# A change to a kernel

A Trainium2 kernel in raw Bass. Each change is traced through the code before it is run; then its result is given, and at the end why.

## The inputs

From the reference program:

~~~python
D_MODEL = 1024
BATCH = 1
SEQ = 256
DEPTH = 2
HEAD_DIM = 64
A_HEADS = D_MODEL // (4 * HEAD_DIM)
B_HEADS = D_MODEL // (2 * HEAD_DIM)
C_HEADS = D_MODEL // HEAD_DIM
A_QK = A_HEADS * 2 * HEAD_DIM
A_VW = A_HEADS * 2 * HEAD_DIM
B_W = B_HEADS * HEAD_DIM
C_W = C_HEADS * HEAD_DIM
EVEN_SPLITS = (A_QK, 2 * A_QK, 2 * A_QK + A_VW, 2 * A_QK + A_VW + B_W,
               2 * A_QK + A_VW + 2 * B_W, 2 * A_QK + A_VW + 3 * B_W)
EVEN_IN = 2 * A_QK + A_VW + 3 * B_W + B_HEADS
EVEN_OUT = A_VW + B_W
N_GROUPS = 4
N_EXPERTS = 8
TOP_K = 2
D_EXPERT = D_MODEL // 2
ROPE_THETA = 10000.0
Q_BLOCK = 128
RMS_EPS = 1e-6
FORGET_BIAS = 3.0
MAX_POS_OFFSET = 1024
kernel_name = 'hybrid_diff_fox_stickbreak_hmoe'
_drawn_inputs = setup_inputs
def setup_inputs(seed: int = 0) -> dict:
    key = jax.random.key(seed)
    ks = jax.random.split(key, 32)
    f32 = jnp.float32
    def nrm(k, shape, s):
        return jax.random.normal(k, shape, f32) * s
    n_even = (DEPTH + 1) // 2
    n_odd = DEPTH // 2
    D = D_MODEL
    positions = (jnp.arange(SEQ, dtype=jnp.int32)[None, :]
                 + jax.random.randint(ks[2], (BATCH, 1), 0, MAX_POS_OFFSET, dtype=jnp.int32))
    return {
        'x': nrm(ks[0], (BATCH, SEQ, D), 1.0),
        'c': nrm(ks[1], (BATCH, D), 1.0),
        'positions': positions,
        'mod_w': nrm(ks[3], (DEPTH, D, 6 * D), 0.5 * D ** -0.5),
        'mod_b': nrm(ks[4], (DEPTH, 6 * D), 0.02),
        'norm1_g': 1.0 + nrm(ks[5], (DEPTH, D), 0.02),
        'norm2_g': 1.0 + nrm(ks[6], (DEPTH, D), 0.02),
        'ev_w_in': nrm(ks[7], (n_even, D, EVEN_IN), D ** -0.5),
        'ev_b_f': FORGET_BIAS + nrm(ks[8], (n_even, B_HEADS), 0.5),
        'ev_qn_a': 1.0 + nrm(ks[9], (n_even, HEAD_DIM), 0.02),
        'ev_kn_a': 1.0 + nrm(ks[10], (n_even, HEAD_DIM), 0.02),
        'ev_lam': nrm(ks[11], (n_even, 4, HEAD_DIM), 0.1),
        'ev_subln_g': 1.0 + nrm(ks[12], (n_even, 2 * HEAD_DIM), 0.02),
        'ev_qn_b': 1.0 + nrm(ks[13], (n_even, HEAD_DIM), 0.02),
        'ev_kn_b': 1.0 + nrm(ks[14], (n_even, HEAD_DIM), 0.02),
        'ev_w_out': nrm(ks[15], (n_even, EVEN_OUT, D), EVEN_OUT ** -0.5),
        'od_w_in': nrm(ks[16], (n_odd, D, 3 * C_W), D ** -0.5),
        'od_w_out': nrm(ks[17], (n_odd, C_W, D), C_W ** -0.5),
        'moe_w_gr': nrm(ks[18], (DEPTH, D, N_GROUPS), D ** -0.5),
        'moe_b_gr': nrm(ks[19], (DEPTH, N_GROUPS), 0.01),
        'moe_w_er': nrm(ks[20], (DEPTH, N_GROUPS, D, N_EXPERTS), D ** -0.5),
        'moe_b_er': nrm(ks[21], (DEPTH, N_GROUPS, N_EXPERTS), 0.01),
        'moe_w1': nrm(ks[22], (DEPTH, N_GROUPS, N_EXPERTS, D, D_EXPERT), D ** -0.5),
        'moe_w3': nrm(ks[23], (DEPTH, N_GROUPS, N_EXPERTS, D, D_EXPERT), D ** -0.5),
        'moe_w2': nrm(ks[24], (DEPTH, N_GROUPS, N_EXPERTS, D_EXPERT, D), D_EXPERT ** -0.5),
    }
def setup_inputs(seed=0):
    import zlib
    import numpy as np
    out = dict(_drawn_inputs(seed))
    spreads = {}
    factors = {'norm1_g': 6.726,
     'norm2_g': 3.399,
     'ev_qn_a': 8.0,
     'ev_kn_a': 8.0,
     'ev_lam': 2.701,
     'ev_subln_g': 8.0,
     'ev_qn_b': 8.0,
     'ev_kn_b': 8.0,
     'moe_b_gr': 8.0,
     'moe_b_er': 6.251}
    for name, (base, spread) in spreads.items():
        noise = np.random.default_rng([zlib.crc32(name.encode()), seed]).standard_normal(out[name].shape)
        drawn = base * np.exp(spread * noise) if base else spread * noise
        out[name] = __import__('jax').numpy.asarray(drawn.astype(out[name].dtype))
    for name, factor in factors.items():
        out[name] = (out[name] * factor).astype(out[name].dtype)
    return out
~~~

## The kernel

This version passes the check below. Parts that the changes do not touch are left out, as marked.

~~~python
import math
from contextlib import ExitStack
import numpy as np
import concourse.bass as bass
from concourse import mybir
ALU = mybir.AluOpType
ACT = mybir.ActivationFunctionType
F32 = mybir.dt.float32
I32 = mybir.dt.int32
AX_X = mybir.AxisListType.X
P = 128
D = 1024
T = 256
TT = T // P
KC = D // P
DEPTH = 2
HD = 64
NHH = 16
GROUPS = 4
EXPERTS = 8
NE = GROUPS * EXPERTS
FE = D // 2
FC = FE // P
# ... lines 24 to 26 left out
COL = 512
RING = 6
MOD_UNITS = 6 * D // COL
# ... lines 30 to 35 stand in the diff
SCALE = HD ** -0.5
EPS = 1e-6
# ... lines 38 to 46 left out
        self.eng, self.sem, self.n, self.more = eng, sem, 0, 0
    def link(self, ins):
        self.n += 1
        ins.then_inc(self.sem, 1)
        self.eng.wait_ge(self.sem, self.n + self.more)
class Machine:
    pass
def allocate(nc, ctx):
# ... lines 55 to 57 left out
    def sem(name):
        return ctx.enter_context(nc.semaphore(name))
    m.bank = [ctx.enter_context(nc.psum_tensor(f"bank{i}", [P, COL], F32)) for i in range(8)]
# ... lines 61 to 63 left out
    m.hT = sb("hT", [P, KC, T])
    m.mod = sb("mod", [P, 6, D])
    m.g_row = sb("g_row", [P, D])
# ... lines 67 to 73 stand in the diff
    m.hidT = m.region[:, 2 * D + FE:3 * D].rearrange("p (c s) -> p c s", c=FC)
    m.silu = m.region[:, 3 * D:3 * D + FE]
# ... lines 76 to 78 left out
    m.raw = [sb(f"raw{i}", [P, COL]) for i in range(2)]
    m.normed = [sb(f"normed{i}", [P, COL]) for i in range(2)]
    m.tmp = sb("tmp", [P, COL])
    m.tmp2 = sb("tmp2", [P, COL])
    m.sc = [m.raw[i][:, 0:ATT] for i in range(2)]
    m.pr = [sb(f"pr{i}", [P, ATT]) for i in range(2)]
    m.pT = [sb(f"pT{i}", [P, ATT]) for i in range(2)]
    m.c_col = sb("c_col", [P, KC])
    m.c_act = sb("c_act", [P, KC])
    m.c_wide = sb("c_wide", [P, KC, 32])
    m.ident = sb("ident", [P, P])
    m.upper = sb("upper", [P, P])
    m.above = sb("above", [P, P])
    m.ones = sb("ones", [P, T])
# ... lines 93 to 98 stand in the diff
    m.head_row = m.h[:, 0, :].rearrange("p (h q) -> p h q", h=8)
    m.pos_i = sb("pos_i", [P, TT], I32)
    m.pos = sb("pos", [P, TT])
    m.inv = sb("inv", [P, HD // 2])
    m.ang = m.normed[0][:, 0:4 * TT * HD // 2].rearrange("p (i t e) -> p i t e", i=4, t=TT)
    m.cos = sb("cos", [P, TT, HD // 2])
# ... lines 105 to 112 stand in the diff
    m.f_t = sb("f_t", [P, 3, TT, 8])
    m.log_f = sb("log_f", [P, TT, 8])
# ... lines 115 to 133 left out
    m.rounds_f = sb("rounds_f", [P, ROUNDS])
    m.over = sb("over", [P, ROUNDS])
# ... lines 136 to 142 stand in the diff
    m.pool_step = sem("pool_step")
    names = """consts rows_ready c_act_done c_ready mod_part_copied mod_sum mod_ready sq_done var_ready rstd_done h_ready hT_turned hT_copied
# ... lines 145 to 152 stand in the diff
        for path in ("first", "more"):
            m.moe[l, path] = {n: sem(f"{n}_{path}{l}") for n in (
# ... lines 155 to 162 left out
def slot_of(unit):
    return unit % RING
# ... lines 165 to 172 left out
    which, step = divmod(u, 4)
# ... lines 174 to 179 left out
def slot_wide(m, slot):
# ... lines 181 to 196 stand in the diff
        for u in range(DENSE_UNITS):
            g = g0 + u
            if g >= RING:
                sp.wait_ge(m.ring_used, g - RING + 1)
            sp.dma_start(slot_wide(m, slot_of(g)), dense_source(l, u)).then_inc(m.ring_full[slot_of(g)], 16)
# ... lines 202 to 210 left out
        with sp.Fori(1, ROUNDS) as r:
            with sp.If(sp.value_load(m.over_i[0:1, bass.ds(r, 1)]) > 0):
                sp.wait_ge(m.ring_used, g0 + QUAD_UNITS * QUADS)
                with sp.Fori(0, QUADS) as quad:
                    n = (r - 1) * QUADS + quad
                    for u in range(QUAD_UNITS):
                        if u >= RING:
                            sp.wait_ge(s["used"], QUAD_UNITS * n + u - RING + 1)
                        sp.dma_start(slot_quad(m, u % RING), expert_unit(m, a, l, quad, u)).then_inc(
# ... lines 220 to 228 stand in the diff
    def mask(tile, pattern, mult, op, fill, base=0):
        return pool.affine_select(out=tile, in_=tile, compare_op=op, fill=fill, base=base,
                                  pattern=pattern, channel_multiplier=mult)
    pool.memset(m.ones[:, :], 1.0).then_inc(done, 1)
# ... lines 233 to 244 left out
    for lo in (0, 2 * P):
# ... lines 246 to 256 left out
    for b in range(2):
# ... lines 258 to 263 stand in the diff
            m.s["sb_masked"], 1)
CONSTS = 2 + HD // 2 + 3 + 4 + 2
def spread(ap, rows=P):
# ... lines 267 to 273 stand in the diff
    for i, n in enumerate(("ev_qn_a", "ev_kn_a", "ev_qn_b", "ev_kn_b")):
        act.dma_start(m.head_g[:, i, :], spread(a[n][0])).then_inc(got, 16)
    act.dma_start(m.sub_g[:, :], spread(a["ev_subln_g"][0])).then_inc(got, 16)
    act.dma_start(m.lam_in[:, :, :], spread(a["ev_lam"][0])).then_inc(got, 16)
    act.dma_start(m.f_b[:, :], spread(a["ev_b_f"][0])).then_inc(got, 16)
    w_in = a["ev_w_in"][0].rearrange("(p k) n -> p k n", k=KC)
    act.dma_start(m.f_w[:, :, :], w_in[:, :, IN_UNITS * COL:IN_UNITS * COL + 8]).then_inc(got, 16)
    for l in range(DEPTH):
        act.dma_start(m.r_w[:, l, :, 0:GROUPS],
                      a["moe_w_gr"][l].rearrange("(p k) g -> p k g", k=KC)).then_inc(m.got["router"], 16)
        for g in range(GROUPS):
            lo = GROUPS + EXPERTS * g
            act.dma_start(m.r_w[:, l, :, lo:lo + EXPERTS],
                          a["moe_w_er"][l, g].rearrange("(p k) e -> p k e", k=KC)).then_inc(m.got["router"], 16)
# ... lines 288 to 322 stand in the diff
            for k in range(KC):
                last = pe.transpose(bank[4 + 2 * t + k // 4][:, (k % 4) * P:(k % 4 + 1) * P],
                                    m.h[:, t, k:D:KC], m.ident[:, :])
            last.then_inc(turned, 1)
    def products(b, t, w, cols=COL):
        for k in range(KC):
            last = pe.matmul(bank[b][:, 0:cols], m.hT[:, k, t * P:(t + 1) * P], w[:, k, :],
                             start=(k == 0), stop=(k == KC - 1))
        return last
    def forget_gates():
        pe.wait_ge(m.got["small"], 16 * SMALL_LOADS)
        for t in range(TT):
            for k in range(KC):
                last = pe.matmul(bank[7][:, 8 * t:8 * t + 8], m.hT[:, k, t * P:(t + 1) * P], m.f_w[:, k, :],
                                 start=(k == 0), stop=(k == KC - 1))
        last.then_inc(s["f_out"], 1)
    def forget_sums():
# ... lines 340 to 345 left out
        pe.matmul(bank[7][:, 128:256], f0, m.upper[:, :], start=True, stop=True)
# ... lines 347 to 353 stand in the diff
            full(g0 + u)
            if i >= 4:
                pe.wait_ge(s["proj_copied"], i - 3)
            products(i % 4, t, slot_wide(m, slot_of(g0 + u))).then_inc(
# ... lines 358 to 362 left out
            if 2 <= i < 10:
# ... lines 364 to 367 left out
                for c in range(4):
                    last = pe.transpose(bank[5 + j % 2][:, c * P:(c + 1) * P],
# ... lines 370 to 376 stand in the diff
            full(g0 + u)
            if i >= 4:
                pe.wait_ge(s["proj_copied"], base + i - 3)
            w = slot_wide(m, slot_of(g0 + u))
            if u < 4:
                for c in range(2):
                    lo = (2 * half + c) * P
                    for k in range(KC):
                        last = pe.matmul(bank[i % 4][:, c * T:(c + 1) * T], w[:, k, lo:lo + P], m.hT[:, k, :],
                                         start=(k == 0), stop=(k == KC - 1))
            else:
                last = products(i % 4, half, w)
            last.then_inc(s["proj_done"] if half == 0 else m.ring_used, 1)
    def scores(l, hh):
        half, c, a = hh % 2, hh % 8 // 2, 2 * (hh // 8)
        b = bank[hh % 2]
        fox = l == 0 and hh >= 8
        if hh == 0:
            pe.wait_ge(s["proj_copied"], TT * IN_UNITS * (l + 1))
            if l == 0:
                pe.wait_ge(s["qk_copied"], 8)
# ... lines 398 to 404 stand in the diff
            last = pe.matmul(b[:, lo:lo + n], q, k, start=True, stop=not fox, skip_group_check=True)
            if fox:
                last = pe.matmul(b[:, lo:lo + n], m.head_row[64 * half:64 * half + 64, hh - 8, :],
                                 m.cum_k[64 * half:64 * half + 64, 0:n],
# ... lines 409 to 418 stand in the diff
        if l == 0 and w < 4:
            out, wide = w * 2 * HD, 2 * HD
        else:
            out, wide = ((w - 4) * HD + COL if l == 0 else w * HD), HD
        half, lo = divmod(out, COL)
        pT = m.pT[w % 2]
        o0, o1 = (bank[4 + 2 * half + t][:, lo:lo + wide] for t in range(TT))
        v0, v1 = (m.v[:, t, out:out + wide] for t in range(TT))
        pe.matmul(o0, pT[:, 0:P], v0, start=True, stop=True, skip_group_check=True)
        pe.matmul(o1, pT[:, P:2 * P], v0, start=True, stop=False, skip_group_check=True)
# ... lines 429 to 438 stand in the diff
                    pe.wait_ge(s["sb_masked"], w + 1)
# ... lines 440 to 452 stand in the diff
            for t in range(TT):
                products(2 * u + t, t, slot_wide(m, slot_of(g0 + u))).then_inc(
                    s["out_done"] if t == 0 else m.ring_used, 1)
    def route(l):
        pe.wait_ge(s["hT_copied"], 2 * TT * (2 * l + 2))
        pe.wait_ge(m.got["router"], 16 * ROUTER_LOADS)
        for t in range(TT):
            b = bank[0][:, 36 * t:36 * t + 36]
            for k in range(KC):
                pe.matmul(b, m.hT[:, k, t * P:(t + 1) * P], m.r_w[:, l, k, :], start=(k == 0), stop=False)
            last = pe.matmul(b, m.ones[0:1, 0:P], m.r_b[0:1, l, :], start=False, stop=True)
# ... lines 464 to 469 stand in the diff
        pe.matmul(bank[1][:, NE:2 * NE], m.above[:, :], m.sent[:, 1, :], start=False, stop=True)
        pe.matmul(bank[1][:, 2 * NE:3 * NE], m.ones[:, 0:P], m.sent[:, 0, :], start=True, stop=False)
        pe.matmul(bank[1][:, 2 * NE:3 * NE], m.ones[:, 0:P], m.sent[:, 1, :], start=False, stop=True).then_inc(
            s["ranked"], 1)
    def quad_of_experts(e, n, slots, landed, used):
        pe.wait_ge(e["sel_made"], 4 * n + 4)
        for k in range(KC):
            for t in range(TT):
                last = pe.matmul(bank[2 + k // 4][:, (k % 4) * P:(k % 4 + 1) * P], m.h[:, t, k:D:KC],
# ... lines 479 to 501 left out
        for c in range(FC):
# ... lines 503 to 505 left out
            for half in range(2):
                for j in range(4):
                    last = pe.matmul(bank[half][32 * j:32 * j + 32, :], m.hidT[:, c, 32 * j:32 * j + 32],
                                     w[:, j, half * COL:(half + 1) * COL], start=(c == 0), stop=(c == FC - 1),
                                     skip_group_check=True, tile_position=(0, 32 * j))
            last.then_inc(used, 1)
        pe.wait_ge(e["y_copied"], 2 * n + 2)
        for half in range(2):
            for t in range(TT):
                pe.matmul(bank[4 + 2 * half + t][:, :], m.back[:, t, :], m.y_seat[:, half * COL:(half + 1) * COL],
                          start=False, stop=False, skip_group_check=True)
# ... lines 517 to 522 stand in the diff
            quad_of_experts(e, quad, [slot_of(g0 + u) for u in range(QUAD_UNITS)], landed, m.ring_used)
        e = m.moe[l, "more"]
        pe.wait_ge(s["over_ready"], l + 1)
        with pe.Fori(1, ROUNDS) as r:
            with pe.If(pe.value_load(m.over_i[0:1, bass.ds(r, 1)]) > 0):
                with pe.Fori(0, QUADS) as quad:
                    n = (r - 1) * QUADS + quad
                    def landed_more(u):
                        pe.wait_ge(e[f"full{u % RING}"], 32 * n + (16 if u < RING else 32))
                    quad_of_experts(e, n, [u % RING for u in range(QUAD_UNITS)], landed_more, e["used"])
        pe.matmul(bank[7][:, 0:P], m.zeros[:, 0:P], m.zeros[:, 0:P], start=False, stop=True,
                  skip_group_check=True).then_inc(m.moe[l, "end"], 1)
    pe.wait_ge(s["consts"], CONSTS)
# ... lines 536 to 542 stand in the diff
        attend(l)
        turn_tokens(s["o_ready"], s["oT_turned"], l)
        project_out(l)
# ... lines 546 to 551 stand in the diff
    if l == 1:
        return hh
    return hh - 4 if hh >= 8 else hh // 2 if hh % 2 else None
def wait_item(eng, m, done, count, g, t):
    if t == 0:
        eng.wait_ge(done, count + 1)
    else:
        eng.wait_ge(m.ring_used, g + 1)
def program_scalar(act, m, a):
    s, bank = m.s, m.bank
    chain = Chain(act, m.act_step)
    def fn(out, in_, f, **kw):
        return act.activation(out, in_, f, **kw)
    def inverse_root(x, out):
        chain.link(fn(out, x, ACT.Ln))
        return fn(out, out, ACT.Exp, scale=-0.5)
    def norm(n):
# ... lines 569 to 576 left out
        if n + 1 < 2 * DEPTH:
            act.wait_ge(s["g_used"], n + 1)
            g = a["norm1_g" if n % 2 else "norm2_g"][(n + 1) // 2]
            act.dma_start(m.g_row[:, :], spread(g)).then_inc(m.got["g_row"], 16)
    def copy_turned(turned, n, copied):
        for t in range(TT):
            act.wait_ge(turned, TT * n + t + 1)
# ... lines 584 to 599 stand in the diff
                act.copy(m.raw[i % 2][:, :], bank[i % 4][:, :]).then_inc(s["proj_copied"], 1)
            else:
                lo = (u - 4) * COL
                act.copy(m.v[:, t, lo:lo + COL], bank[i % 4][:, :]).then_inc(s["proj_copied"], 1)
# ... lines 604 to 610 left out
            if 1 <= i <= 8:
# ... lines 612 to 614 left out
                act.copy(m.qk[:, j // 2, :, t * P:(t + 1) * P],
                         bank[5 + j % 2][:, :].rearrange("p (c t) -> p c t", c=4)).then_inc(s["qk_copied"], 1)
# ... lines 617 to 623 stand in the diff
            else:
# ... lines 625 to 640 stand in the diff
                    if step <= 9 and step % 2:
                        act.wait_ge(s["w_ready"], 2 * (step // 2))
                    elif step <= 9:
                        act.wait_ge(s["p_turned"], min(step // 2, 4))
                    else:
                        act.wait_ge(s["p_turned"], step - 5)
                for t, lo, n in ((0, 0, P), (1, P, T)):
                    fn(m.pr[step % 2][:, lo:lo + n], m.sc[step % 2][:, lo:lo + n], ACT.Exp, scale=SCALE,
# ... lines 649 to 677 stand in the diff
        fn(m.silu[:, :], bank[0][:, :], ACT.Silu).then_inc(e["silu_done"], 1)
        act.wait_ge(e["turned"], n + 1)
        act.copy(m.back[:, :, :], bank[3][:, 0:TT * P].rearrange("p (t s) -> p t s", t=TT)).then_inc(
# ... lines 681 to 683 left out
    def experts(l):
        with act.Fori(0, QUADS) as quad:
            quad_of_experts(l, "first", quad)
        act.wait_ge(s["over_ready"], l + 1)
# ... lines 688 to 690 left out
                    quad_of_experts(l, "more", (r - 1) * QUADS + quad)
# ... lines 692 to 707 stand in the diff
            project_even()
# ... lines 709 to 713 left out
        copy_turned(s["oT_turned"], l, s["oT_copied"])
# ... lines 715 to 720 stand in the diff
    return bass.AP(ap.tensor, ap.offset + n - 1, [list(ap.ap[0]), [-1, n]])
# ... lines 722 to 725 left out
def program_vector(dve, m):
    s, bank = m.s, m.bank
    chain = Chain(dve, m.dve_step)
    link = chain.link
    tt, ts, stt = dve.tensor_tensor, dve.tensor_scalar, dve.scalar_tensor_tensor
    def angles():
        link(dve.tensor_copy(m.pos[:, :], m.pos_i[:, :]))
        ang, r, turns, t = (m.ang[:, i] for i in (0, 1, 2, 3))
        link(tt(ang, wide(m.pos[:, :], HD // 2), each(m.inv[:, :], TT), ALU.mult))
        link(ts(turns, ang, 1.0 / (2 * math.pi), ROUNDER, ALU.mult, ALU.add))
        link(ts(turns, turns, -ROUNDER, None, ALU.add))
        for part in (TWO_PI_A, TWO_PI_B, TWO_PI_C):
            link(stt(ang, turns, -part, ang, ALU.mult, ALU.add))
        link(ts(t, ang, -1.0, None, ALU.mult))
        link(tt(t, t, ang, ALU.max))
        ts(r, t, -1.0, math.pi / 2, ALU.mult, ALU.add).then_inc(s["ang_ready"], 1)
        ts(ang, ang, PI_BELOW, -PI_BELOW, ALU.min, ALU.max).then_inc(s["ang_ready"], 1)
    def lambdas():
        link(tt(m.lam_t[:, :, :], m.lam_in[:, 0:4:2, :], m.lam_in[:, 1:4:2, :], ALU.mult))
        dve.tensor_reduce(m.lam_s[:, 0:2], m.lam_t[:, :, :], AX_X, ALU.add).then_inc(s["lam_ready"], 1)
# ... lines 746 to 761 stand in the diff
        ts(m.sq_sum[:, 0:TT], m.sq_sum[:, 0:TT], 1.0 / D, EPS, ALU.mult, ALU.add).then_inc(s["var_ready"], 1)
        dve.wait_ge(s["rstd_done"], n + 1)
        dve.wait_ge(s["g_used"], n + 1)
# ... lines 765 to 778 left out
        for lo in (0, 64):
# ... lines 780 to 785 left out
        raw, t, which = m.raw[i % 2], i % TT, i // TT
        tmp, out = m.tmp, m.normed[i % 2]
# ... lines 788 to 807 left out
        cos, sin = each(m.cos[:, t, :], 8), each(m.sin[:, t, :], 8)
# ... lines 809 to 817 left out
        sc, b = m.sc[hh % 2], bank[hh % 2]
# ... lines 819 to 834 left out
    def subtract_parts(w):
        hh = 2 * w + 1
# ... lines 837 to 839 left out
        for t, lo, n in ((0, 0, P), (1, P, T)):
            p0, p1 = m.pr[0][:, lo:lo + n], m.pr[1][:, lo:lo + n]
            link(ts(p1, p1, m.row_inv[:, hh, t:t + 1], None, ALU.mult))
            stt(p0, p0, m.row_inv[:, hh - 1, t:t + 1], p1, ALU.mult, ALU.add).then_inc(s["w_ready"], 1)
    def attend_even():
        for step in range(NHH):
# ... lines 846 to 851 stand in the diff
        for t in range(TT):
            link(dve.tensor_copy(m.h[:, t, 0:COL], bank[4 + t][:, :]))
# ... lines 854 to 861 left out
        keep = 1.0 - (0.8 - 0.6 * math.exp(-0.3 * 0))
        link(ts(m.rstd[:, :], m.rstd[:, :], keep, None, ALU.mult))
        for t in range(TT):
            o = heads(m.h[:, t, 0:COL], 4)
            link(tt(o, o, wide(m.rstd[:, 4 * t:4 * t + 4], 2 * HD), ALU.mult))
# ... lines 867 to 891 stand in the diff
                if half == 1:
                    dve.tensor_copy(m.h[:, t, COL:D], bank[6 + t][:, :]).then_inc(s["o_ready"], 1)
# ... lines 894 to 900 stand in the diff
                cols = slice(u * COL, (u + 1) * COL)
                link(tt(m.tmp[:, :], bank[2 * u + t][:, :], m.mod[:, 2, cols], ALU.mult))
                add_x(t, cols, u == OUT_UNITS - 1 and t == TT - 1)
    def add_x(t, cols, last):
        ins = tt(m.x[:, t, cols], m.x[:, t, cols], m.tmp[:, :], ALU.add)
        if last:
            ins.then_inc(s["x_added"], 1)
        else:
            link(ins)
# ... lines 910 to 914 left out
    def route(l):
# ... lines 916 to 918 left out
        tmp = rt[:, 0]
        gl = m.logit[:, :, 0:GROUPS]
        g_exp, g_hot = rt[:, 1, :, 0:GROUPS], rt[:, 2, :, 0:GROUPS]
# ... lines 922 to 927 stand in the diff
        link(dve.reciprocal(rs[:, 1, :], rs[:, 1, :]))
# ... lines 929 to 934 left out
        link(stt(tmp, hot1, FAR, e_log, ALU.mult, ALU.add))
# ... lines 936 to 941 stand in the diff
        link(dve.reciprocal(rs[:, 5, :], rs[:, 5, :]))
# ... lines 943 to 964 left out
        dve.tensor_copy(m.over_i[:, :], m.over[:, :]).then_inc(s["over_ready"], 1)
# ... lines 966 to 991 left out
    def experts(l):
        with dve.Fori(0, QUADS) as quad:
            quad_of_experts(l, "first", quad, quad, m.iota[:, 0:SEATS])
        with dve.Fori(1, ROUNDS) as r:
            with dve.If(dve.value_load(m.over_i[0:1, bass.ds(r, 1)]) > 0):
                with dve.Fori(0, QUADS) as quad:
# ... lines 998 to 1017 stand in the diff
            for i in range(8):
# ... lines 1019 to 1068 left out
~~~

## The check

Each version is built for the chip and then run in the instruction-level simulator with its race detector on. The run must end, and the outputs must be finite and agree with the reference within bounds. A version can fail by a data race, a semaphore race, a deadlock, NaN or inf, wrong values, a read of memory that it has not written, or a refusal by the build. The simulator fills memory that was never written with NaN and refuses most reads of bytes that still belong to an earlier tile.

## Change 1, to the kernel above

~~~diff
--- before.py
+++ after.py
@@ -30,6 +30,12 @@
 IN_UNITS = 6
 OUT_UNITS = D // COL
 DENSE_UNITS = MOD_UNITS + IN_UNITS + OUT_UNITS
+FIRST_MOD, LATE_MOD = 4, 10
+IN_AT = FIRST_MOD
+OUT_AT = LATE_MOD + IN_UNITS
+MOD_AT = [j if j < FIRST_MOD else j + IN_UNITS if j < LATE_MOD else j + IN_UNITS + OUT_UNITS
+          for j in range(MOD_UNITS)]
+LAG = (2, 3)
 QUAD_UNITS = 12
 LAYER_UNITS = DENSE_UNITS + QUAD_UNITS * QUADS
 ATT = P + T
@@ -67,7 +73,7 @@
     m.region = sb("region", [P, 6 * D])
     m.qk = m.region[:, 0:4 * D].rearrange("p (a c t) -> p a c t", a=4, c=4)
     m.v = m.region[:, 4 * D:6 * D].rearrange("p (t n) -> p t n", t=TT)
-    m.mod_b = m.region[0:1, :]
+    m.mod_part = [m.hT[:, 2 * i:2 * i + 2, :].rearrange("p k t -> p (k t)") for i in range(2)]
     m.seated = m.region[:, 0:D].rearrange("p (k s) -> p k s", k=KC)
     m.y_seat = m.region[:, D:2 * D]
     m.hid = m.region[:, 2 * D:2 * D + FE]
@@ -93,6 +99,7 @@
     m.quarter = sb("quarter", [P, P])
     m.zeros = sb("zeros", [1, COL])
     m.causal = sb("causal", [P, ATT])
+    m.carry = m.causal
     m.strict = sb("strict", [P, ATT])
     m.iota = sb("iota", [P, T])
     m.iota_i = m.raw[0][:, 0:T].bitcast(I32)
@@ -105,8 +112,8 @@
     m.sin = sb("sin", [P, TT, HD // 2])
     m.head_g = sb("head_g", [P, 4, HD])
     m.sub_g = sb("sub_g", [P, 2 * HD])
-    m.lam_in = m.raw[1][:, 0:4 * HD].rearrange("p (i e) -> p i e", i=4)
-    m.lam_t = m.raw[1][:, 4 * HD:6 * HD].rearrange("p (i e) -> p i e", i=2)
+    m.lam_in = m.region[:, 0:4 * HD].rearrange("p (i e) -> p i e", i=4)
+    m.lam_t = m.region[:, 4 * HD:6 * HD].rearrange("p (i e) -> p i e", i=2)
     m.lam_s = sb("lam_s", [P, 4])
     m.f_w = sb("f_w", [P, KC, 8])
     m.f_b = sb("f_b", [P, 8])
@@ -136,7 +143,7 @@
     m.over_i = sb("over_i", [P, ROUNDS], I32)
     m.ring_full = [sem(f"ring_full{i}") for i in range(RING)]
     m.ring_used = sem("ring_used")
-    m.got = {n: sem(f"got_{n}") for n in ("x", "c", "small", "mod_b", "g_row", "router")}
+    m.got = {n: sem(f"got_{n}") for n in ("x", "c", "small", "mod_b", "mod_b_gate2", "g_row", "router")}
     m.stored = sem("stored")
     m.dve_step = sem("dve_step")
     m.act_step = sem("act_step")
@@ -145,8 +152,8 @@
         proj_done proj_copied var8_ready rstd8_done qk_normed qk_turned qk_copied f_out f_abs f_exp f_ln f_ready cum_done cum_copied
         ang_ready trig_done lam_ready lam_exp
         scored sc_moved sc_ready prob_done w_ready p_turned pT_copied pv_done o_ready o_normed oT_turned oT_copied
-        out_done x_added z_read sb_soft sb_arg sb_exp sb_masked
-        routed r_shift r_exp r_gap r_gap_exp sent_ready ranked over_ready g_used"""
+        out_done x_added carry_ready sb_soft sb_arg sb_exp sb_masked
+        routed r_shift r_exp r_gap r_gap_exp sent_ready ranked over_ready g_used y_ready"""
     m.s = {n: sem(n) for n in names.split()}
     m.moe = {}
     for l in range(DEPTH):
@@ -181,16 +188,15 @@
     return m.ring[:, slot, :].rearrange("p (k n) -> p k n", k=KC)
 def program_sync(sp, m, a, out):
     sp.dma_start(m.c_col[:, :], a["c"].rearrange("b (p k) -> (b p) k", k=KC)).then_inc(m.got["c"], 16)
-    sp.dma_start(m.x[:, :, :], a["x"].rearrange("b (t p) d -> p (b t) d", p=P)).then_inc(m.got["x"], 16)
     def dense_source(l, u):
-        if u < MOD_UNITS:
-            w, n = a["mod_w"][l], u
-        elif u < MOD_UNITS + IN_UNITS:
+        if u in MOD_AT:
+            w, n = a["mod_w"][l], MOD_AT.index(u)
+        elif u >= OUT_AT:
+            w = (a["ev_w_out"] if l == 0 else a["od_w_out"])[0]
+            n = u - OUT_AT
+        else:
             w = (a["ev_w_in"] if l == 0 else a["od_w_in"])[0]
-            n = IN_ORDER[l][u - MOD_UNITS]
-        else:
-            w = (a["ev_w_out"] if l == 0 else a["od_w_out"])[0]
-            n = u - MOD_UNITS - IN_UNITS
+            n = IN_ORDER[l][u - IN_AT]
         return w.rearrange("(p k) n -> p k n", k=KC)[:, :, n * COL:(n + 1) * COL]
     for l in range(DEPTH):
         g0 = l * LAYER_UNITS
@@ -220,9 +226,13 @@
                             s[f"full{u % RING}"], 16)
                     sp.wait_ge(s["used"], QUAD_UNITS * (n + 1))
                     sp.sem_inc(s["quads"], 1)
-    sp.wait_ge(m.s["x_added"], 2 * DEPTH)
-    sp.dma_start(out.rearrange("b (t p) d -> p (b t) d", p=P), m.x[:, :, :]).then_inc(m.stored, 16)
-    sp.wait_ge(m.stored, 16)
+    rows = out.rearrange("b (t p) d -> p (b t) d", p=P)
+    for i in range(OUT_UNITS * TT):
+        half, t = divmod(i, TT)
+        cols = slice(half * COL, (half + 1) * COL)
+        sp.wait_ge(m.s["y_ready"], i + 1)
+        sp.dma_start(rows[:, t, cols], m.x[:, t, cols]).then_inc(m.stored, 16)
+    sp.wait_ge(m.stored, 16 * OUT_UNITS * TT)
 IN_ORDER = [[0, 1, 3, 4, 2, 5], [0, 2, 1, 3, 4, 5]]
 def program_pool(pool, m):
     done, step = m.s["consts"], m.pool_step
@@ -258,6 +268,11 @@
         mask(m.head_row, [[-1, 8], [0, P]], 1, ALU.not_equal, 1.0, base=-64 * b).then_inc(
             step if b == 0 else m.s["rows_ready"], 1)
         pool.wait_ge(step, 14)
+    pool.wait_ge(m.s["sc_moved"], NHH)
+    pool.memset(m.carry[:, :], 1.0).then_inc(step, 1)
+    pool.wait_ge(step, 15)
+    for lo, base in ((0, -1), (P, P - 1), (2 * P, -1)):
+        mask(m.carry[:, lo:lo + P], [[-1, P]], 1, ALU.is_gt, 0.0, base=base).then_inc(m.s["carry_ready"], 1)
     for hh in range(NHH):
         pool.wait_ge(m.s["sb_exp"], hh + 1)
         pool.tensor_tensor(m.pr[hh % 2][:, :], m.pr[hh % 2][:, :], m.strict[:, :], ALU.mult).then_inc(
@@ -267,7 +282,9 @@
     return ap.partition_broadcast(rows)
 def small_loads(act, m, a):
     got = m.got["small"]
-    act.dma_start(m.mod_b, a["mod_b"][0:1, :]).then_inc(m.got["mod_b"], 16)
+    act.dma_start(m.x[:, :, :], a["x"].rearrange("b (t p) d -> p (b t) d", p=P)).then_inc(m.got["x"], 16)
+    load_mod_b(act, m, a, 0, True)
+    load_mod_b(act, m, a, 0, False)
     act.dma_start(m.g_row[:, :], spread(a["norm1_g"][0])).then_inc(m.got["g_row"], 16)
     act.dma_start(m.pos_i[:, :], a["positions"].rearrange("b (t p) -> p (b t)", p=P),
                   allow_slow_non_contiguous=True).then_inc(got, 16)
@@ -288,35 +305,41 @@
         act.dma_start(m.r_b[0:1, l, 0:GROUPS], a["moe_b_gr"][l:l + 1, :]).then_inc(m.got["router"], 16)
         act.dma_start(m.r_b[0:1, l, GROUPS:GROUPS + NE],
                       a["moe_b_er"][l:l + 1].rearrange("a g e -> a (g e)")).then_inc(m.got["router"], 16)
+def load_mod_b(act, m, a, l, early):
+    b = a["mod_b"][l:l + 1, :].rearrange("a (r d) -> a r d", r=6)
+    if early:
+        act.dma_start(m.mod[0:1, 0:5, :], b[:, 0:5, :]).then_inc(m.got["mod_b"], 16)
+    else:
+        act.dma_start(m.mod[0:1, 5:6, :], b[:, 5:6, :]).then_inc(m.got["mod_b_gate2"], 16)
 SMALL_LOADS = 9
 ROUTER_LOADS = DEPTH * (GROUPS + 3)
 def program_tensor(pe, m):
     s, bank = m.s, m.bank
     def full(g):
         pe.wait_ge(m.ring_full[slot_of(g)], fills(g))
-    def mod_products(l):
-        for j in range(MOD_UNITS + 1):
-            if j < MOD_UNITS:
-                g = l * LAYER_UNITS + j
-                full(g)
-                if j >= 2:
-                    pe.wait_ge(s["mod_part_copied"], MOD_UNITS * l + j - 1)
-                w = slot_wide(m, slot_of(g))
-                for k in range(KC):
-                    q = 32 * (k % 4)
-                    last = pe.matmul(bank[j % 2][q:q + 32, :], m.c_wide[:, k, :], w[:, k, :],
-                                     start=(k < 4), stop=(k >= 4), skip_group_check=True, tile_position=(0, q))
-                last.then_inc(m.ring_used, 1)
-            if j >= 1:
-                i = j - 1
-                pe.wait_ge(s["mod_part_copied"], MOD_UNITS * l + i + 1)
-                if i >= 2:
-                    pe.wait_ge(s["mod_ready"], MOD_UNITS * l + i - 1)
-                if i == 0:
-                    pe.wait_ge(m.got["mod_b"], 16 * (l + 1))
-                pe.matmul(bank[2 + i % 2][:, :], m.quarter[:, :], m.raw[i % 2][:, :], start=True, stop=False)
-                pe.matmul(bank[2 + i % 2][:, :], m.ones[0:1, 0:P], m.mod_b[:, i * COL:(i + 1) * COL],
-                          start=False, stop=True).then_inc(s["mod_sum"], 1)
+    def mod_products(l, j):
+        g = l * LAYER_UNITS + MOD_AT[j]
+        full(g)
+        if j >= FIRST_MOD:
+            pe.wait_ge(s["mod_ready"], MOD_UNITS * l + j)
+        elif j >= 2:
+            pe.wait_ge(s["mod_part_copied"], MOD_UNITS * l + j - 1)
+        w = slot_wide(m, slot_of(g))
+        for k in range(KC):
+            q = 32 * (k % 4)
+            last = pe.matmul(bank[mod_bank(j)][q:q + 32, :], m.c_wide[:, k, :], w[:, k, :],
+                             start=(k < 4), stop=(k >= 4), skip_group_check=True, tile_position=(0, q))
+        last.then_inc(m.ring_used, 1)
+    def mod_sums(l, j):
+        pe.wait_ge(s["mod_part_copied"], MOD_UNITS * l + j + 1)
+        if 2 <= j < FIRST_MOD:
+            pe.wait_ge(s["mod_ready"], MOD_UNITS * l + j - 1)
+        pe.wait_ge(m.got["mod_b" if j < LATE_MOD else "mod_b_gate2"], 16 * (l + 1))
+        b = bank[mod_sum_bank(j)]
+        row, half = divmod(j, 2)
+        pe.matmul(b[:, :], m.quarter[:, :], mod_part(m, j), start=True, stop=False)
+        pe.matmul(b[:, :], m.ones[0:1, 0:P], m.mod[0:1, row, half * COL:(half + 1) * COL],
+                  start=False, stop=True).then_inc(s["mod_sum"], 1)
     def turn_tokens(ready, turned, n):
         for t in range(TT):
             pe.wait_ge(ready, TT * n + t + 1)
@@ -347,7 +370,7 @@
         pe.matmul(bank[7][:, 256:384], f0, m.ones[:, 0:P], start=True, stop=False)
         pe.matmul(bank[7][:, 256:384], f1, m.upper[:, :], start=False, stop=True).then_inc(s["cum_done"], 1)
     def project_even():
-        g0 = MOD_UNITS
+        g0 = IN_AT
         items = TT * IN_UNITS
         for i in range(items):
             u, t = divmod(i, TT)
@@ -370,7 +393,7 @@
                                         m.normed[j % 2][:, c * P:(c + 1) * P], m.ident[:, :])
                 last.then_inc(s["qk_turned"], 1)
     def project_odd():
-        g0 = LAYER_UNITS + MOD_UNITS
+        g0 = LAYER_UNITS + IN_AT
         base = TT * IN_UNITS
         for i in range(TT * IN_UNITS):
             u, half = divmod(i, 2)
@@ -398,7 +421,7 @@
                 pe.wait_ge(s["cum_copied"], 2)
                 pe.wait_ge(s["rows_ready"], 2)
         if hh >= 2:
-            pe.wait_ge(s["sc_ready"] if l == 0 else s["z_read"], hh - 1)
+            pe.wait_ge(s["sc_moved"] if l == 0 else s["sb_arg"], hh - 1)
         for t, lo, n in ((0, 0, P), (1, P, T)):
             q = m.qk[64 * half:64 * half + 64, a, c, t * P:(t + 1) * P]
             k = m.qk[64 * half:64 * half + 64, a + 1, c, 0:n]
@@ -409,10 +432,10 @@
                                  start=False, stop=True, skip_group_check=True)
         last.then_inc(s["scored"], 1)
     def turn_weights(l, w, src, n):
-        if w >= 2:
-            pe.wait_ge(s["pT_copied"], n - 1)
+        if w >= 1:
+            pe.wait_ge(s["pT_copied"], n)
         for i in range(3):
-            last = pe.transpose(bank[2 + w % 2][:, i * P:(i + 1) * P], src[:, i * P:(i + 1) * P], m.ident[:, :])
+            last = pe.transpose(bank[2][:, i * P:(i + 1) * P], src[:, i * P:(i + 1) * P], m.ident[:, :])
         last.then_inc(s["p_turned"], 1)
     def mix_values(l, w, n):
         pe.wait_ge(s["pT_copied"], n + 1)
@@ -429,10 +452,11 @@
         pe.matmul(o1, pT[:, 2 * P:3 * P], v1, start=False, stop=True, skip_group_check=True).then_inc(
             s["pv_done"], 1)
     def attend(l):
-        for step in range(NHH + 3):
+        for step in range(NHH + LAG[l] + 1):
             if step < NHH:
                 scores(l, step)
-            w = weights_of(l, step - 2)
+            hh = step - LAG[l]
+            w = weights_of(l, hh)
             if w is not None:
                 n = 12 * l + w
                 if l == 1:
@@ -440,13 +464,18 @@
                 elif w < 4:
                     pe.wait_ge(s["w_ready"], 2 * (w + 1))
                 else:
-                    pe.wait_ge(s["prob_done"], 2 * (step - 1))
-                turn_weights(l, w, m.pr[0 if l == 0 and w < 4 else (step - 2) % 2], n)
-            w = weights_of(l, step - 3)
+                    pe.wait_ge(s["prob_done"], 2 * (hh + 1))
+                turn_weights(l, w, m.pr[0 if l == 0 and w < 4 else hh % 2], n)
+            w = weights_of(l, hh - 1)
             if w is not None:
                 mix_values(l, w, 12 * l + w)
+            j, phase = between(step)
+            if phase == 0:
+                mod_products(l, j)
+            if phase == 1:
+                mod_sums(l, j)
     def project_out(l):
-        g0 = l * LAYER_UNITS + MOD_UNITS + IN_UNITS
+        g0 = l * LAYER_UNITS + OUT_AT
         pe.wait_ge(s["oT_copied"], 2 * TT * (l + 1))
         for u in range(OUT_UNITS):
             full(g0 + u)
@@ -464,6 +493,9 @@
         last.then_inc(s["routed"], 1)
         for b in range(4, 8):
             pe.matmul(bank[b][:, :], m.zeros[:, 0:P], m.zeros[:, :], start=True, stop=False, skip_group_check=True)
+        for j in range(LATE_MOD, MOD_UNITS):
+            mod_products(l, j)
+            mod_sums(l, j)
         pe.wait_ge(s["sent_ready"], l + 1)
         pe.matmul(bank[1][:, 0:NE], m.above[:, :], m.sent[:, 0, :], start=True, stop=True)
         pe.matmul(bank[1][:, NE:2 * NE], m.ones[:, 0:P], m.sent[:, 0, :], start=True, stop=False)
@@ -517,6 +549,7 @@
     def experts(l):
         g0 = l * LAYER_UNITS + DENSE_UNITS
         e = m.moe[l, "first"]
+        pe.wait_ge(s["mod_ready"], MOD_UNITS * (l + 1))
         with pe.Fori(0, QUADS) as quad:
             def landed(u):
                 pe.wait_ge(m.ring_full[slot_of(g0 + u)], fills(g0 + u) + 32 * quad)
@@ -536,7 +569,11 @@
     pe.wait_ge(m.pool_step, 12)
     pe.wait_ge(s["c_ready"], 1)
     for l in range(DEPTH):
-        mod_products(l)
+        for j in range(FIRST_MOD + 1):
+            if j < FIRST_MOD:
+                mod_products(l, j)
+            if j:
+                mod_sums(l, j - 1)
         turn_tokens(s["h_ready"], s["hT_turned"], 2 * l)
         pe.wait_ge(s["hT_copied"], 2 * TT * (2 * l + 1))
         (project_even if l == 0 else project_odd)()
@@ -546,6 +583,15 @@
         turn_tokens(s["h_ready"], s["hT_turned"], 2 * l + 1)
         route(l)
         experts(l)
+def mod_bank(j):
+    return j % 2 if j < FIRST_MOD else 3
+def mod_sum_bank(j):
+    return 2 + j % 2 if j < FIRST_MOD else 3
+def mod_part(m, j):
+    return m.mod_part[j % 2] if FIRST_MOD <= j < LATE_MOD else m.raw[j % 2][:, :]
+def between(step):
+    i, phase = divmod(step, 3)
+    return (FIRST_MOD + i, phase) if FIRST_MOD + i < LATE_MOD else (None, None)
 def weights_of(l, hh):
     if not 0 <= hh < NHH:
         return None
@@ -584,16 +630,15 @@
             for i in range(2):
                 act.copy(m.hT[:, 4 * i:4 * i + 4, t * P:(t + 1) * P],
                          bank[4 + 2 * t + i][:, :].rearrange("p (k t) -> p k t", k=4)).then_inc(copied, 1)
-    def mod(l):
-        for j in range(MOD_UNITS):
-            act.wait_ge(s["mod_sum"], MOD_UNITS * l + j + 1)
-            row, half = divmod(j, 2)
-            act.copy(m.mod[:, row, half * COL:(half + 1) * COL], bank[2 + j % 2][:, :]).then_inc(
-                s["mod_ready"], 1)
+    def mod_result(l, j):
+        act.wait_ge(s["mod_sum"], MOD_UNITS * l + j + 1)
+        row, half = divmod(j, 2)
+        act.copy(m.mod[:, row, half * COL:(half + 1) * COL], bank[mod_sum_bank(j)][:, :]).then_inc(
+            s["mod_ready"], 1)
     def project_even():
         for i in range(TT * IN_UNITS):
             u, t = divmod(i, TT)
-            wait_item(act, m, s["proj_done"], u, MOD_UNITS + u, t)
+            wait_item(act, m, s["proj_done"], u, IN_AT + u, t)
             if i < 8:
                 if i >= 2:
                     act.wait_ge(s["qk_normed"], i - 1)
@@ -617,7 +662,7 @@
     def project_odd():
         for i in range(TT * IN_UNITS):
             u, half = divmod(i, 2)
-            wait_item(act, m, s["proj_done"], IN_UNITS + u, LAYER_UNITS + MOD_UNITS + u, half)
+            wait_item(act, m, s["proj_done"], IN_UNITS + u, LAYER_UNITS + IN_AT + u, half)
             if u < 4:
                 out = m.qk[:, u, 2 * half:2 * half + 2, :]
                 act.copy(out, bank[i % 4][:, :].rearrange("p (c t) -> p c t", c=2)).then_inc(s["proj_copied"], 1)
@@ -625,16 +670,16 @@
                 lo = (u - 4) * COL
                 act.copy(m.v[:, half, lo:lo + COL], bank[i % 4][:, :]).then_inc(s["proj_copied"], 1)
     def copy_weights(l, step):
-        w = weights_of(l, step - 2)
+        w = weights_of(l, step - LAG[l])
         if w is None:
             return
         n = 12 * l + w
         act.wait_ge(s["p_turned"], n + 1)
         if w >= 2:
             act.wait_ge(s["pv_done"], n - 1)
-        act.copy(m.pT[w % 2][:, :], bank[2 + w % 2][:, 0:ATT]).then_inc(s["pT_copied"], 1)
+        act.copy(m.pT[w % 2][:, :], bank[2][:, 0:ATT]).then_inc(s["pT_copied"], 1)
     def attend_even():
-        for step in range(NHH + 2):
+        for step in range(NHH + LAG[0]):
             if step < NHH:
                 act.wait_ge(s["sc_ready"], step + 1)
                 if step >= 2:
@@ -649,29 +694,39 @@
                        bias=m.low[:, step, t:t + 1], accum_out=m.row_sum[:, step, t:t + 1]).then_inc(
                         s["prob_done"], 1)
             copy_weights(0, step)
+            j, phase = between(step)
+            if phase == 2:
+                mod_result(0, j)
     def attend_odd():
-        for step in range(NHH + 2):
+        for step in range(NHH + LAG[1]):
             if step < NHH:
                 b = step % 2
                 act.wait_ge(s["scored"], NHH + step + 1)
                 if step >= 2:
-                    act.wait_ge(s["sb_arg"], 2 * (step - 1))
+                    act.wait_ge(s["sb_arg"], step - 1)
                 chain.link(fn(m.sc[b][:, :], bank[b][:, 0:ATT], ACT.Abs, scale=SCALE))
                 chain.link(fn(m.sc[b][:, :], m.sc[b][:, :], ACT.Exp, scale=-1.0))
                 fn(m.sc[b][:, :], m.sc[b][:, :], ACT.Ln, bias=1.0).then_inc(s["sb_soft"], 1)
-                act.wait_ge(s["sb_arg"], 2 * (step + 1))
-                if step >= 2:
-                    act.wait_ge(s["p_turned"], 12 + step - 1)
-                fn(m.pr[b][:, :], m.normed[b][:, 0:ATT], ACT.Exp).then_inc(s["sb_exp"], 1)
+            hh = step - 1
+            if 0 <= hh < NHH:
+                act.wait_ge(s["sb_arg"], hh + 1)
+                if hh >= 2:
+                    act.wait_ge(s["p_turned"], 12 + hh - 1)
+                fn(m.pr[hh % 2][:, :], m.normed[hh % 2][:, 0:ATT], ACT.Exp).then_inc(s["sb_exp"], 1)
             copy_weights(1, step)
+            j, phase = between(step)
+            if phase == 2:
+                mod_result(1, j)
     def norm_heads():
         act.wait_ge(s["var8_ready"], 9)
         inverse_root(m.sq_sum[:, :], m.rstd[:, :]).then_inc(s["rstd8_done"], 1)
     def route(l):
         act.wait_ge(s["r_shift"], l + 1)
         fn(m.rt[:, 1, :, 0:GROUPS], m.rt[:, 1, :, 0:GROUPS], ACT.Exp).then_inc(s["r_exp"], 1)
+        mod_result(l, LATE_MOD)
         act.wait_ge(s["r_gap"], l + 1)
         fn(m.rs[:, 4, :], m.rs[:, 4, :], ACT.Exp).then_inc(s["r_gap_exp"], 1)
+        mod_result(l, LATE_MOD + 1)
     def quad_of_experts(l, path, n):
         e = m.moe[l, path]
         wait_used(act, m, l, path, n, 4)
@@ -692,16 +747,18 @@
     small_loads(act, m, a)
     act.wait_ge(m.got["c"], 16)
     fn(m.c_act[:, :], m.c_col[:, :], ACT.Silu).then_inc(s["c_act_done"], 1)
-    act.wait_ge(s["ang_ready"], 2)
-    fn(m.sin[:, :, :], m.ang[:, 0], ACT.Sin).then_inc(s["trig_done"], 1)
-    fn(m.cos[:, :, :], m.ang[:, 1], ACT.Sin).then_inc(s["trig_done"], 1)
-    act.wait_ge(s["lam_ready"], 1)
-    fn(m.lam_s[:, 2:4], m.lam_s[:, 0:2], ACT.Exp).then_inc(s["lam_exp"], 1)
     for l in range(DEPTH):
         if l:
             act.wait_ge(s["x_added"], 2 * l)
-            act.dma_start(m.mod_b, a["mod_b"][l:l + 1, :]).then_inc(m.got["mod_b"], 16)
-        mod(l)
+            load_mod_b(act, m, a, l, False)
+        for j in range(FIRST_MOD):
+            mod_result(l, j)
+        if l == 0:
+            act.wait_ge(s["ang_ready"], 2)
+            fn(m.sin[:, :, :], m.ang[:, 0], ACT.Sin).then_inc(s["trig_done"], 1)
+            fn(m.cos[:, :, :], m.ang[:, 1], ACT.Sin).then_inc(s["trig_done"], 1)
+            act.wait_ge(s["lam_ready"], 1)
+            fn(m.lam_s[:, 2:4], m.lam_s[:, 0:2], ACT.Exp).then_inc(s["lam_exp"], 1)
         norm(2 * l)
         copy_turned(s["hT_turned"], 2 * l, s["hT_copied"])
         if l == 0:
@@ -715,6 +772,8 @@
         norm(2 * l + 1)
         copy_turned(s["hT_turned"], 2 * l + 1, s["hT_copied"])
         route(l)
+        if l + 1 < DEPTH:
+            load_mod_b(act, m, a, l + 1, True)
         experts(l)
 def backwards(ap):
     n = ap.shape[-1]
@@ -746,16 +805,15 @@
         dve.wait_ge(s["lam_exp"], 1)
         init = 0.8 - 0.6 * math.exp(-0.3 * 0)
         link(stt(m.lam_s[:, 0:1], m.lam_s[:, 3:4], -init, m.lam_s[:, 2:3], ALU.add, ALU.subtract))
-    def mod(l):
-        for j in range(MOD_UNITS):
-            dve.wait_ge(m.ring_used, l * LAYER_UNITS + j + 1)
-            if j >= 2:
-                dve.wait_ge(s["mod_sum"], MOD_UNITS * l + j - 1)
-            dve.tensor_copy(m.raw[j % 2][:, :], bank[j % 2][:, :]).then_inc(s["mod_part_copied"], 1)
+    def copy_mod_part(l, j):
+        dve.wait_ge(m.ring_used, l * LAYER_UNITS + MOD_AT[j] + 1)
+        if j >= 2:
+            dve.wait_ge(s["mod_sum"], MOD_UNITS * l + j - 1)
+        dve.tensor_copy(mod_part(m, j), bank[mod_bank(j)][:, :]).then_inc(s["mod_part_copied"], 1)
     def norm(n):
         l, row = n // 2, 3 * (n % 2)
         scale, shift = m.mod[:, row + 1, :], m.mod[:, row, :]
-        dve.wait_ge(s["mod_ready"], MOD_UNITS * (l + 1))
+        dve.wait_ge(s["mod_ready"], MOD_UNITS * l + (LATE_MOD if n % 2 else FIRST_MOD))
         dve.wait_ge(m.got["g_row"], 16 * (n + 1))
         stt(scale, scale, 1.0, m.g_row[:, :], ALU.add, ALU.mult).then_inc(s["g_used"], 1)
         dve.wait_ge(s["sq_done"], TT * (n + 1))
@@ -846,6 +904,10 @@
             soften(step)
             if step >= 2 and step % 2 == 0 and step <= 8:
                 subtract_parts(step // 2 - 1)
+            j, phase = between(step)
+            if phase == 1:
+                copy_mod_part(0, j)
+        copy_mod_part(0, LATE_MOD - 1)
         dve.wait_ge(s["prob_done"], 2 * NHH)
         link(dve.reciprocal(m.row_inv[:, 8:16, :], m.row_sum[:, 8:16, :]))
         dve.wait_ge(s["pv_done"], 12)
@@ -867,25 +929,25 @@
             tt(o, o, each(m.sub_g[:, :], 4), ALU.mult).then_inc(s["o_ready"], 1)
     def break_stick(hh):
         b = hh % 2
-        z, sp, arg, keep, later = bank[b][:, 0:ATT], m.sc[b], m.normed[b], m.tmp, m.tmp2
+        z, sp, arg, keep, kept = bank[b][:, 0:ATT], m.sc[b][:, :], m.normed[b][:, 0:ATT], m.tmp, m.tmp2
+        keep, kept = keep[:, 0:ATT], kept[:, 0:ATT]
         dve.wait_ge(s["sb_soft"], hh + 1)
+        link(ts(keep, z, -SCALE, 0.0, ALU.mult, ALU.min))
+        link(tt(keep, keep, sp, ALU.subtract))
+        link(dve.tensor_tensor_scan(backwards(kept), backwards(m.carry[:, :]), backwards(keep), 0.0,
+                                    ALU.mult, ALU.add))
         if hh >= 2:
             dve.wait_ge(s["sb_exp"], hh - 1)
-        link(ts(arg[:, 0:ATT], z, SCALE, 0.0, ALU.mult, ALU.min))
-        link(tt(arg[:, 0:ATT], arg[:, 0:ATT], sp[:, :], ALU.subtract))
-        stt(keep[:, 0:ATT], z, -SCALE, arg[:, 0:ATT], ALU.mult, ALU.add).then_inc(s["z_read"], 1)
-        dve.wait_ge(s["z_read"], hh + 1)
-        link(tt(keep[:, 0:ATT], keep[:, 0:ATT], m.strict[:, :], ALU.mult))
-        for lo, n in ((0, P), (P, T)):
-            link(dve.tensor_tensor_scan(backwards(later[:, lo:lo + n]), m.ones[:, 0:n],
-                                        backwards(keep[:, lo:lo + n]), 0.0, ALU.mult, ALU.add))
-        for lo, n in ((0, P), (P, T)):
-            tt(arg[:, lo:lo + n - 1], arg[:, lo:lo + n - 1], later[:, lo + 1:lo + n], ALU.add).then_inc(
-                s["sb_arg"], 1)
-        dve.wait_ge(s["sb_arg"], 2 * (hh + 1))
+        stt(arg, z, SCALE, kept, ALU.mult, ALU.add).then_inc(s["sb_arg"], 1)
+        dve.wait_ge(s["sb_arg"], hh + 1)
     def attend_odd():
-        for hh in range(NHH):
-            break_stick(hh)
+        dve.wait_ge(s["carry_ready"], 3)
+        for step in range(NHH):
+            break_stick(step)
+            j, phase = between(step)
+            if phase == 1:
+                copy_mod_part(1, j)
+        copy_mod_part(1, LATE_MOD - 1)
         dve.wait_ge(s["pv_done"], 12 + NHH)
         for half in range(2):
             for t in range(TT):
@@ -894,7 +956,8 @@
                 else:
                     link(dve.tensor_copy(m.h[:, t, 0:COL], bank[4 + t][:, :]))
     def add_attention(l):
-        g0 = l * LAYER_UNITS + MOD_UNITS + IN_UNITS
+        g0 = l * LAYER_UNITS + OUT_AT
+        dve.wait_ge(s["mod_ready"], MOD_UNITS * l + FIRST_MOD + 2)
         for u in range(OUT_UNITS):
             for t in range(TT):
                 wait_item(dve, m, s["out_done"], OUT_UNITS * l + u, g0 + u, t)
@@ -922,6 +985,7 @@
         e_log, hot1, hot2, within = rt[:, 3], rt[:, 4], rt[:, 5], rt[:, 6]
         link(dve.tensor_reduce(rs[:, 0, :], gl, AX_X, ALU.max))
         tt(g_exp, gl, wide(rs[:, 0, :], GROUPS), ALU.subtract).then_inc(s["r_shift"], 1)
+        copy_mod_part(l, LATE_MOD)
         first_of(gl, rs[:, 0, :], GROUPS, g_hot, tmp[:, :, 0:GROUPS])
         dve.wait_ge(s["r_exp"], l + 1)
         link(dve.tensor_reduce(rs[:, 1, :], g_exp, AX_X, ALU.add))
@@ -936,6 +1000,7 @@
         link(dve.tensor_reduce(rs[:, 3, :], tmp, AX_X, ALU.max))
         tt(rs[:, 4, :], rs[:, 3, :], rs[:, 2, :], ALU.subtract).then_inc(s["r_gap"], 1)
         link(dve.tensor_copy(rt[:, 7], tmp))
+        copy_mod_part(l, LATE_MOD + 1)
         first_of(rt[:, 7], rs[:, 3, :], EXPERTS, hot2, tmp)
         dve.wait_ge(s["r_gap_exp"], l + 1)
         link(ts(rs[:, 5, :], rs[:, 4, :], 1.0, None, ALU.add))
@@ -998,20 +1063,28 @@
                     quad_of_experts(l, "more", (r - 1) * QUADS + quad, quad,
                                     m.iota[:, bass.ds(SEATS * r, SEATS)])
         dve.wait_ge(m.moe[l, "end"], 1)
-        for half in range(2):
-            for t in range(TT):
-                cols = slice(half * COL, (half + 1) * COL)
-                link(tt(m.tmp[:, :], bank[4 + 2 * half + t][:, :], m.mod[:, 5, cols], ALU.mult))
-                add_x(t, cols, half == 1 and t == TT - 1)
+        dve.wait_ge(s["mod_ready"], MOD_UNITS * (l + 1))
+        for i in range(OUT_UNITS * TT):
+            half, t = divmod(i, TT)
+            cols = slice(half * COL, (half + 1) * COL)
+            link(tt(m.tmp[:, :], bank[4 + 2 * half + t][:, :], m.mod[:, 5, cols], ALU.mult))
+            if l + 1 < DEPTH:
+                add_x(t, cols, i == OUT_UNITS * TT - 1)
+            else:
+                tt(m.x[:, t, cols], m.x[:, t, cols], m.tmp[:, :], ALU.add).then_inc(s["y_ready"], 1)
+                dve.wait_ge(s["y_ready"], i + 1)
     dve.wait_ge(s["c_act_done"], 1)
     dve.tensor_copy(m.c_wide[:, :, :], wide(m.c_act[:, :], 32)).then_inc(s["c_ready"], 1)
     dve.wait_ge(s["consts"], CONSTS)
     link(ts(m.weight[:, :], m.iota[:, 0:EXPERTS], -1.0, float(EXPERTS), ALU.mult, ALU.add))
-    dve.wait_ge(m.got["small"], 16 * SMALL_LOADS)
-    angles()
-    lambdas()
     for l in range(DEPTH):
-        mod(l)
+        for j in range(FIRST_MOD):
+            copy_mod_part(l, j)
+        if l == 0:
+            dve.wait_ge(m.got["small"], 16 * SMALL_LOADS)
+            dve.wait_ge(s["mod_sum"], FIRST_MOD)
+            angles()
+            lambdas()
         norm(2 * l)
         if l == 0:
             forget()
~~~

### Trace

1. The hunks, in order.
- Constants: FIRST_MOD=4, LATE_MOD=10, IN_AT=4, OUT_AT=16, MOD_AT, LAG.
- Buffers: `mod_b` leaves `region`; `mod_part` aliases hT; `carry` aliases `causal`; `lam_in`/`lam_t` move from raw[1] to `region`.
- Semaphores: `mod_b_gate2`, `carry_ready` and `y_ready` added; `z_read` gone.
- Sync: x load removed, new unit order, output stored in four pieces.
- Pool: carry built after `sc_moved` reaches 16.
- ACT loads: x, and mod_b into `m.mod` row 0.
- PE: mod products/sums split over prologue, attention and route; turned weights use bank 2 only; `scores` waits change.
- ACT: `mod_result` interleaved; odd exp one step late.
- DVE: `copy_mod_part` interleaved, new `break_stick`, final adds.

2. Unit order. MOD_AT = 0..3, 10..15, 18, 19. The input projection takes 4..9 and the output projection 16, 17. DENSE_UNITS is still 20. PE issues in that order: prologue, projection, attention, `project_out`, route. `dense_source` tests `u in MOD_AT` first, so 18 does not become an output unit. One `ring_used` increment comes per unit, and the Trainium skill (TensorE: Matmul & The Clock Gate) states that matmuls complete in program order. DVE's wait for MOD_AT[j]+1 is therefore exact.

3. Are bias rows in `m.mod` overwritten early? PE reads `m.mod[0:1, row, ...]`, then increments `mod_sum`. ACT copies over that half only after `mod_sum >= 12l+j+1`. The layer 1 load of rows 0..4 is issued after ACT has waited for `hT_turned` of norm 1, which follows DVE's reads of rows 2, 3 and 4. ACT's own copies are covered through `mod_ready`, DVE, `h_ready` and PE. Row 5 is loaded after `x_added >= 2`, the last read of that row. Waits of 16*(l+1) match one load per layer on each semaphore. Closed.

4. Prologue banks. Products j=0..3 use banks 0/1, sums use 2/3. Sum 2 needs `mod_ready >= 12l+1`, sum 3 needs 12l+2. Parts go to raw[0]/raw[1]; `lam_in` is no longer there. Its new place, region columns 0..383, is first overwritten by ACT's projection copies, after ACT's `lam_ready` wait. `iota_i` in raw[0] is behind DVE's `consts` wait.

5. Middle mods. `between`: j=4 at steps 0,1,2; j=5 at 3,4,5; j=9 at 15,16,17. PE runs 0..18 in layer 0 and 0..19 in layer 1. ACT runs 0..17 and 0..18, so step 17 is reached in both. DVE runs 0..15, giving j=4..8, and then `copy_mod_part(.., LATE_MOD - 1)` gives j=9.
 Bank 3: `scores` at hh=0 waits for all `proj_copied`. DVE reads the product, PE waits `mod_part_copied >= 12l+j+1` and writes the sum, ACT reads it, and the next product waits `mod_ready >= 12l+j`. Transposes now use bank 2 only. No two engines meet in bank 3.

6. hT as scratch. The part is two k rows of 256, 512 contiguous columns. DVE writes after `ring_used` for a product issued behind every projection and forget-gate read. Part j waits `mod_sum >= 12l+j-1`, so j-2 was consumed. ACT's oT copies into hT come after `mod_result(9)`, which waited for sum 9. Closed.

7. Layer 0 deadlock? ACT step 2 waits `p_turned >= 1`, set in PE step 3, while PE step 3 has `mod_products(5)` waiting for `mod_ready` 5, set by ACT step 2. The turn comes before `mod_products` in the step, so it clears. At PE step 4, `mod_sums(5)` waits for DVE step 4: `subtract_parts(1)` concerns heads 2 and 3, which ACT step 3 finished; ACT step 3 needs `w_ready >= 2` from DVE step 2. PE step 5 then turns w=1, releasing ACT step 4. At step 9, w=3 is turned before `mod_products(7)`. At step 10, `pT_copied >= 4` is met by ACT step 9. Step 16 needs j=9, copied after DVE step 15. Closed.

8. Layer 1 deadlock? At PE step s, `scores` needs `sb_arg >= s-1`, from `break_stick(s-2)`. The turn of s-3 needs its exp, run in ACT step s-2. ACT step s needs `p_turned >= 12+s-2`, which PE step s supplies after the scores. DVE's `break_stick(s)` needs `sb_exp >= s-1`, from ACT step s-1. The part copy follows at DVE step s, with its product from PE step s-1. Mixing w at step w+4 needs the copy of ACT step w+3. No cycle.

9. Single bank 2: `turn_weights` waits `pT_copied >= n`, exactly the previous transpose copied; w=0 is behind `proj_copied`. For w>=2, pT's reuse still waits `pv_done >= n-1`.

10. Carry values. `is_gt` keeps 1 where base+p-j>0. Section 0: j<p-1. Section P (base 127): j<127+p. Section 2P: j<p-1. The backward scan gives kept[j] = carry[j]*kept[j+1] + keep[j]. For p=5 in section 0, carry[4]=0, so kept[4]=keep[4] and kept[3] adds keep[3]: the sum over j..p-1. Crossing from 2P to P is wanted except at p=0, where 127-127=0 gives 0. At column 127 of section 0, p-128 is never positive, so 0. keep = min(-z,0)-softplus(-|z|) is log(1-sigmoid), and z+keep is log sigmoid, so arg equals the old formula. Masked entries stay finite and at most 0 before exp; `m.strict` removes them. Correct.

11. Carry ordering. Pool's step count is 14 after the b=0 mask, so the memset reaches 15 and the masks wait for it. DVE waits `carry_ready >= 3`. Overwriting `causal` relies on `sc_moved` being one increment per head at or after the read of bank and mask; that body of `soften` is left out. Its name and the per-head wait agree with one, but this is not provable here. `scores` in layer 0 rests on the same line.

12. break_stick hazards. raw[b] is rewritten after `sb_arg >= step-1`, the last op of head step-2. z's last read is the op carrying `sb_arg`. normed[b] is rewritten after `sb_exp >= hh-1`. tmp and tmp2 are linked, which the skill page on VectorE requires, since its DRAIN does not make a read-after-write safe. Operands are reversed fp32 APs within their tensors.

13. Route. After `r_shift`, DVE copies part 10 into raw[0]; ACT does `r_exp` before `mod_result(10)`. Product 11 waits `mod_ready >= 12l+11`. DVE copies part 11 after `r_gap`, and ACT does `r_gap_exp` before result 11. Bank 3 was freed by `add_attention` through `hT_copied`; `experts` waits `mod_ready >= 12(l+1)` before banks 2/3 are reused. `rt` and `rs` are declared in unprinted lines. No cycle.

14. Gates and output. `add_attention` waits 12l+6 (row 2), norm 1 waits 12l+10 (rows 3, 4), the end waits 12(l+1). Four `y_ready` increments match four stores and the wait of 64. No printed wait needs `x_added` 4.

15. No fault is found in printed lines. The riskiest access is Pool's rewrite of `causal`, closed by `pool.wait_ge(m.s["sc_moved"], NHH)` if the unseen increment sits on the masking read; next is hT as scratch, closed by the `ring_used` wait. The forecast is a pass, with residual risk of a race there.

Verdict before the run: it passes the check (chance of passing: 83 in 100).

### Result

The version passed the check.

## Why change 1 passed

A near version failed with a data race:

~~~text
PsumBankConflict: PSUM bank conflict (core 0): PE WRITE(bank3) and the earlier Activation READ(bank3) both use PSUM bank 3, partitions 0-31, and nothing orders them: the earlier instruction is Activation instruction #151 and engine PE is only synchronized with Activation instructions through #150.
Prior Instruction I-2877 : ACT TensorCopy wait:S[mod_sum]>=12 out=[dt.float32@mod_set+5632:[[6144, 128], [1, 512]]] in=[dt.float32@bank3_set:[[512, 128], [1, 512]]]  update:S[mod_ready]++1
[cut]
~~~

From that version to this one:

~~~diff
--- before.py
+++ after.py
@@ -550,4 +550,5 @@
         g0 = l * LAYER_UNITS + DENSE_UNITS
         e = m.moe[l, "first"]
+        pe.wait_ge(s["mod_ready"], MOD_UNITS * (l + 1))
         with pe.Fori(0, QUADS) as quad:
             def landed(u):
~~~

The tightest place is PSUM bank 3 where routing meets the experts. `mod_sum_bank(j)` returns 3 for the late units, so ACT's `mod_result(l, LATE_MOD + 1)` reads bank 3 at the end of `route`. `quad_of_experts` then has PE write `bank[2 + k // 4]`, which is bank 3 for k of 4 and above.

The only printed wait that orders the two is `pe.wait_ge(s["mod_ready"], MOD_UNITS * (l + 1))` in `experts`. PE's previous `mod_ready` wait, in `mod_products` for unit 11, reaches 12l+11 and so covers only `mod_result` of unit 10. DVE's wait on `r_gap_exp` does not help PE either, since ACT issues `mod_result` 11 after that Exp.

The near version lacks just that line. Its message names an ACT read of bank 3 with `mod_sum` >= 12 that writes `mod_set+5632`. That is 5*1024 + 512, row 5 half 1, so unit 11 of layer 0. PE was ordered only through ACT instruction #150, and the read is #151. The message does not name the PE instruction; it is likely the first bank 3 matmul of `quad_of_experts`.

The rule comes from the message. The skill page on PSUM agrees: two engines in one bank and quadrant at once raise `PSUM_COLLISION`.

The trace in hindsight. The forecast was right. Step 13 decided it: "`experts` waits `mod_ready ≥ 12(l+1)` before banks 2/3 are reused" is exactly the line that the near version lacks.

Step 1 is false in "mod_b into `m.mod` row 0": `load_mod_b` writes partition 0, rows 0 to 4 and then row 5, as step 3 uses it.

Step 15 ranked the carry rewrite and the hT scratch as riskiest and did not list bank 3. Step 11 rested on the left-out body of `soften`. The pass settles for the simulator the doubt about `causal`, and also the deadlock questions of steps 7 and 8; the chip was not run.

To carry over. When a PSUM bank gains a new reader late in a phase, find the next phase's first writer of that bank on another engine and check that its wait count covers the last read, not the one before it.
